# A change to a kernel

A Trainium2 kernel in Tile. Each change is traced through the code before it is run; then its result is given, and at the end why.

## The inputs

From the reference program:

~~~python
D_MODEL = 2048
BATCH = 1
SEQ = 256
DEPTH = 2
N_MEM = 256
GRID_W = 64
HEAD_DIM = 128
MIX_WIDTH = D_MODEL
MEM_HEADS = 4
MEM_WIDTH = MEM_HEADS * HEAD_DIM
TOK_WIDTH = MIX_WIDTH - MEM_WIDTH
CHUNK = 128
A_GROUPS = TOK_WIDTH // HEAD_DIM
A_GROUP_DIM = HEAD_DIM
Q_HEADS = TOK_WIDTH // HEAD_DIM
KV_HEADS = 4
Q_PER_KV = Q_HEADS // KV_HEADS
KV_WIDTH = KV_HEADS * HEAD_DIM
Q_BLOCK = 128
ROPE_THETA = 10000.0
ROPE_PAIRS = HEAD_DIM // 4
D_FF = ((8 * D_MODEL // 3 + 255) // 256) * 256
N_MIXERS = 2
N_A = (DEPTH + 1) // 2
N_B = DEPTH // 2
EPS = 1e-6
kernel_name = "hybrid_gmlp_axial_gqa_memory_encoder"
_drawn_inputs = setup_inputs
def setup_inputs(seed: int = 0) -> dict:
    key = jax.random.key(seed)
    ks = jax.random.split(key, 20)
    f32 = jnp.float32
    def nrm(k, shape, fan_in):
        return jax.random.normal(k, shape, f32) * (fan_in ** -0.5)
    def gain(k, shape):
        return 1.0 + 0.02 * jax.random.normal(k, shape, f32)
    return {
        "x": jax.random.normal(ks[0], (BATCH, SEQ, D_MODEL), f32),
        "mem": jax.random.normal(ks[1], (BATCH, N_MEM, D_MODEL), f32),
        "g_mix": gain(ks[2], (DEPTH, D_MODEL)),
        "g_ffn": gain(ks[3], (DEPTH, D_MODEL)),
        "w_in_a": nrm(ks[4], (N_A, D_MODEL, 2 * TOK_WIDTH + MEM_WIDTH), D_MODEL),
        "g_v_a": gain(ks[5], (N_A, TOK_WIDTH)),
        "w_spatial": nrm(ks[6], (N_A, A_GROUPS, CHUNK, CHUNK), CHUNK),
        "b_spatial": 0.02 * jax.random.normal(ks[7], (N_A, A_GROUPS, CHUNK), f32),
        "w_in_b": nrm(ks[8], (N_B, D_MODEL, TOK_WIDTH + 2 * KV_WIDTH + MEM_WIDTH), D_MODEL),
        "g_q_b": gain(ks[9], (N_B, HEAD_DIM)),
        "g_k_b": gain(ks[10], (N_B, HEAD_DIM)),
        "g_mem": gain(ks[11], (DEPTH, D_MODEL)),
        "w_mem_kv": nrm(ks[12], (DEPTH, D_MODEL, 2 * MEM_WIDTH), D_MODEL),
        "g_mq": gain(ks[13], (DEPTH, HEAD_DIM)),
        "g_mk": gain(ks[14], (DEPTH, HEAD_DIM)),
        "w_out": nrm(ks[15], (DEPTH, MIX_WIDTH, D_MODEL), MIX_WIDTH),
        "w_gate_up": nrm(ks[16], (DEPTH, D_MODEL, 2 * D_FF), D_MODEL),
        "w_down": nrm(ks[17], (DEPTH, D_FF, D_MODEL), D_FF),
    }
def setup_inputs(seed=0):
    import zlib
    import numpy as np
    out = dict(_drawn_inputs(seed))
    spreads = {}
    factors = {'g_mix': 3.162,
     'g_ffn': 3.025,
     'g_v_a': 4.681,
     'b_spatial': 4.845,
     'g_q_b': 8.0,
     'g_k_b': 8.0,
     'g_mem': 8.0,
     'g_mq': 8.0,
     'g_mk': 8.0}
    for name, (base, spread) in spreads.items():
        noise = np.random.default_rng([zlib.crc32(name.encode()), seed]).standard_normal(out[name].shape)
        drawn = base * np.exp(spread * noise) if base else spread * noise
        out[name] = __import__('jax').numpy.asarray(drawn.astype(out[name].dtype))
    for name, factor in factors.items():
        out[name] = (out[name] * factor).astype(out[name].dtype)
    return out
~~~

## The kernel

This version passes the check below.

~~~python
from contextlib import ExitStack
import numpy as np
import concourse.bass as bass
import concourse.tile as tile
from concourse import mybir
from concourse.masks import make_identity
from concourse._compat import with_exitstack
F32 = mybir.dt.float32
F32R = mybir.dt.float32r
AF = mybir.ActivationFunctionType
ALU = mybir.AluOpType
AX = mybir.AxisListType
P = 128
D = 2048
S = 256
DEPTH = 2
HD = 128
TOK = 1536
MEMW = 512
DFF = 5632
GRID_W = 64
ROPE_THETA = 10000.0
EPS = 1e-6
NB = 512
NT = S // P
KD = D // P
KC2 = 2
KC4 = 4
class Parts:
    def __init__(self):
        self.ap = {}
    def put(self, kc, t, hi, lo):
        self.ap[kc, t] = (hi, lo)
    def get(self, kc, t):
        return self.ap[kc, t]
@with_exitstack
def encoder(ctx: ExitStack, tc: tile.TileContext, x, mem, g_mix, g_ffn, w_in_a, g_v_a, w_spatial, b_spatial,
            w_in_b, g_q_b, g_k_b, g_mem, w_mem_kv, g_mq, g_mk, w_out, w_gate_up, w_down, rope_c, rope_s, out):
    nc = tc.nc
    PS = bass.MemoryType.PSUM
    const = ctx.enter_context(tc.tile_pool(name="const", bufs=1))
    xp = ctx.enter_context(tc.tile_pool(name="xp", bufs=1))
    hp = ctx.enter_context(tc.tile_pool(name="hp", bufs=16))
    ap_ = ctx.enter_context(tc.tile_pool(name="ap", bufs=44))
    wp = ctx.enter_context(tc.tile_pool(name="wp", bufs=4))
    kp = ctx.enter_context(tc.tile_pool(name="kp", bufs=2))
    sp = ctx.enter_context(tc.tile_pool(name="sp", bufs=4))
    dram = ctx.enter_context(tc.tile_pool(name="dram", bufs=1, space=bass.MemoryType.DRAM))
    psa = ctx.enter_context(tc.tile_pool(name="psa", bufs=4, space=PS))
    psm = ctx.enter_context(tc.tile_pool(name="psm", bufs=4, space=PS))
    uid = [0]
    def nm(s):
        uid[0] += 1
        return f"{s}_{uid[0]}"
    def big(dt=F32):
        return ap_.tile([P, NB], dt, tag="a", name=nm("a"))
    def small(n, long=False):
        return sp.tile([P, n], F32, tag=f"{'r' if long else 's'}{n}", name=nm(f"s{n}"), bufs=8 if long else 6)
    def misc():
        return psm.tile([P, NB], F32, tag="m", name=nm("m"))
    def v4(a):
        return a.rearrange("p (c n) -> p c n", n=P)
    def bcast4(col):
        return col.unsqueeze(2).to_broadcast([P, 4, P])
    junk = kp.tile([P, NB], F32, name="junk", bufs=1)
    clock = [0]
    queue = []
    def later(delay, fn):
        queue.append((clock[0] + delay, len(queue), fn))
    def tick():
        clock[0] += 1
        run_due(clock[0])
    def run_due(until):
        while True:
            due = sorted(q for q in queue if q is not None and q[0] <= until)
            if not due:
                return
            queue[due[0][1]] = None
            due[0][2]()
    def flush():
        run_due(1 << 30)
    ident = const.tile([P, P], F32, name="ident")
    make_identity(nc, ident)
    mhalf = const.tile([P, 8], F32, name="mhalf")
    nc.gpsimd.memset(mhalf, -0.5)
    X = [[xp.tile([P, NB], F32, name=f"x_{t}_{j}") for j in range(4)] for t in range(NT)]
    def load_x(t, j):
        nc.sync.dma_start(X[t][j], x[0, t * P:(t + 1) * P, j * NB:(j + 1) * NB])
    gst, gcol = {}, {}
    def load_gain(kind, g):
        gst[kind] = const.tile([32, P], F32, name=f"gst_{kind}")
        nc.scalar.dma_start(gst[kind], g.rearrange("l (c p) -> (l c) p", p=P))
    def gain_columns(kind):
        gcol[kind] = const.tile([P, 32], F32, name=f"gcol_{kind}")
        gps = misc()
        nc.tensor.transpose(gps[:, :32], gst[kind], ident[:32, :32])
        nc.vector.tensor_copy(gcol[kind], gps[:, :32])
    def gslice(kind, l):
        return gcol[kind][:, 16 * l:16 * l + 16]
    load_gain("mix", g_mix)
    nc.scalar.activation(junk[:, :8], mhalf, AF.Square)
    load_x(0, 0)
    gain_columns("mix")
    bst = const.tile([12, P], F32, name="bst")
    bcol = const.tile([P, 12], F32, name="bcol")
    rc = const.tile([P, NT, P], F32, name="rc")
    rs = const.tile([P, NT, P], F32, name="rs")
    ghead = {}
    def load_head_gain(key, src, scale=None):
        t = const.tile([P, P], F32, name=f"gh_{key}")
        nc.scalar.dma_start(t, src.partition_broadcast(P))
        if scale is not None:
            nc.gpsimd.tensor_scalar(t, t, scale, 0.0, ALU.mult, ALU.add)
        ghead[key] = t
    def load_rest_of_constants():
        load_gain("mem", g_mem)
        load_gain("ffn", g_ffn)
        nc.scalar.dma_start(bst, b_spatial[0])
        for l in range(DEPTH):
            load_head_gain(f"mq{l}", g_mq[l], HD ** -0.5)
            load_head_gain(f"mk{l}", g_mk[l])
        load_head_gain("q", g_q_b[0], HD ** -0.5)
        load_head_gain("k", g_k_b[0])
        nc.scalar.dma_start(rc, rope_c.rearrange("(t p) d -> p t d", p=P))
        nc.scalar.dma_start(rs, rope_s.rearrange("(t p) d -> p t d", p=P))
    def columns():
        gain_columns("mem")
        gain_columns("ffn")
        bps = misc()
        nc.tensor.transpose(bps[:, :12], bst, ident[:12, :12])
        nc.vector.tensor_copy(bcol, bps[:, :12])
    def rsqrt_mean(ss, n, width, r=None):
        m = small(n)
        nc.gpsimd.tensor_scalar(m, ss, 1.0 / width, EPS, ALU.mult, ALU.add)
        if r is None:
            r = small(n, long=True)
        nc.gpsimd.tensor_tensor(r, m, mhalf[:, :n], ALU.pow)
        return r
    def split(src, pool, tag, shape):
        hi = pool.tile(shape, F32R, tag=tag, name=nm("hi"))
        lo = pool.tile(shape, F32R, tag=tag, name=nm("lo"))
        nc.scalar.copy(hi, src)
        nc.vector.tensor_tensor(lo, src, hi.bitcast(F32), ALU.subtract)
        return hi, lo
    def matmul3(out, a, b, start, stop):
        nc.tensor.matmul(out, lhsT=a[0], rhs=b[0], start=start, stop=False)
        nc.tensor.matmul(out, lhsT=a[1], rhs=b[0], start=False, stop=False)
        nc.tensor.matmul(out, lhsT=a[0], rhs=b[1], start=False, stop=stop)
    def transpose4(src, dst):
        for c in range(4):
            nc.tensor.transpose(dst[:, c * P:(c + 1) * P], src[:, c * P:(c + 1) * P], ident)
    def square_sum(src, out):
        nc.scalar.activation(junk, src, AF.Square, accum_out=out)
    def norm_piece(src, t, j, g, parts, pool, tag):
        tp = misc()
        transpose4(src, tp)
        gained(tp, t, j, g, parts, pool, tag)
        return tp
    def gained(tp, t, j, g, parts, pool, tag):
        hi = pool.tile([P, 4, P], F32R, tag=tag, name=nm("hi"))
        lo = pool.tile([P, 4, P], F32R, tag=tag, name=nm("lo"))
        for c in range(4):
            gc = g[:, 4 * j + c:4 * j + c + 1]
            nc.scalar.activation(hi[:, c, :], v4(tp)[:, c, :], AF.Copy, scale=gc)
            nc.vector.scalar_tensor_tensor(lo[:, c, :], v4(tp)[:, c, :], gc, hi[:, c, :].bitcast(F32), ALU.mult,
                                           ALU.subtract)
            parts.put(4 * j + c, t, hi[:, c, :], lo[:, c, :])
    class Norm:
        def __init__(self):
            self.ss = [small(4, long=True) for _ in range(NT)]
        def add(self, src, t, j):
            square_sum(src, self.ss[t][:, j:j + 1])
        def finish(self, out=(None, None)):
            self.r = []
            for t in range(NT):
                tot = small(1)
                nc.vector.tensor_reduce(tot, self.ss[t], AX.X, ALU.add)
                self.r.append(rsqrt_mean(tot, 1, D, out[t]))
    class Linear:
        def __init__(self, parts, w, n0, nk=KD):
            self.parts, self.w, self.n0, self.left, self.first, self.raw = parts, w, n0, nk, True, {}
            self.acc = [psa.tile([P, NB], F32, tag="acc", name=nm("acc")) for _ in range(NT)]
        def fetch(self, k0, n):
            raw = wp.tile([P, KC4, NB], F32, tag="raw", name=nm("raw"), bufs=3)
            src = self.w[k0 * P:(k0 + n) * P, self.n0:self.n0 + NB]
            nc.sync.dma_start(raw[:, :n], src.rearrange("(c p) n -> p c n", p=P))
            self.raw[k0] = raw
        def run(self, units):
            for k0, n in units:
                if k0 not in self.raw:
                    self.fetch(k0, n)
                raw = self.raw.pop(k0)
                for s in range(0, n, KC2):
                    m = min(KC2, n - s)
                    rw = raw[:, s:s + m]
                    whi = wp.tile([P, KC2, NB], F32R, tag="whi", name=nm("whi"))[:, :m]
                    wlo = wp.tile([P, KC2, NB], F32R, tag="wlo", name=nm("wlo"), bufs=3)[:, :m]
                    nc.scalar.copy(whi, rw)
                    nc.vector.tensor_tensor(wlo, rw, whi.bitcast(F32), ALU.subtract)
                    self.left -= m
                    for t in range(NT):
                        for c in range(m):
                            matmul3(self.acc[t], self.parts.get(k0 + s + c, t), (whi[:, c, :], wlo[:, c, :]),
                                    self.first and c == 0, self.left == 0 and c == m - 1)
                    self.first = False
                    tick()
            return self.acc
    kd = [(k, KC4) for k in range(0, KD, KC4)]
    def linear(parts, w, n0, units=kd, nk=KD):
        return Linear(parts, w, n0, nk).run(units)
    def head_norm(acc, r, gain, rope=False):
        ss = small(8)
        for t in range(NT):
            for h in range(4):
                hs = slice(h * P, (h + 1) * P)
                nc.scalar.activation(junk[:, hs], acc[t][:, hs], AF.Square, scale=r[t],
                                     accum_out=ss[:, 4 * t + h:4 * t + h + 1])
        rh = rsqrt_mean(ss, 8, HD)
        res = []
        for t in range(NT):
            rr = small(4)
            nc.vector.tensor_scalar(rr, rh[:, 4 * t:4 * t + 4], r[t], None, ALU.mult)
            qn = big()
            for h in range(4):
                hs = slice(h * P, (h + 1) * P)
                nc.vector.scalar_tensor_tensor(qn[:, hs], acc[t][:, hs], rr[:, h:h + 1], gain, ALU.mult, ALU.mult)
            if rope:
                q5 = qn.rearrange("p (n a h e) -> p n a h e", a=2, h=2, e=32)
                t1 = big()
                nc.vector.tensor_tensor(v4(t1), v4(qn), rc[:, t, :].unsqueeze(1).to_broadcast([P, 4, P]), ALU.mult)
                t2 = big()
                t25 = t2.rearrange("p (n a h e) -> p n a h e", a=2, h=2, e=32)
                rs4 = rs[:, t, :].rearrange("p (a h e) -> p a h e", h=2, e=32)
                for h in range(2):
                    nc.vector.tensor_tensor(t25[:, :, :, h, :], q5[:, :, :, 1 - h, :],
                                            rs4[:, :, h, :].unsqueeze(1).to_broadcast([P, 4, 2, 32]), ALU.mult)
                nc.vector.tensor_tensor(t1, t1, t2, ALU.add)
                qn = t1
            res.append(qn)
        return res
    def heads_T(qn):
        hi = [ap_.tile([P, 2, S], F32R, tag="a", name=nm("hi")) for _ in range(2)]
        lo = [ap_.tile([P, 2, S], F32R, tag="a", name=nm("lo")) for _ in range(2)]
        for t in range(NT):
            ts = slice(t * P, (t + 1) * P)
            tp = misc()
            transpose4(qn[t], tp)
            for pr in range(2):
                src = v4(tp)[:, 2 * pr:2 * pr + 2, :]
                nc.scalar.copy(hi[pr][:, :, ts], src)
                nc.vector.tensor_tensor(lo[pr][:, :, ts], src, hi[pr][:, :, ts].bitcast(F32), ALU.subtract)
        return hi, lo
    def attend(qn, waits, keys, values, kv_of, kc0, parts):
        st = {}
        def head(p, h):
            return p[0][h // 2][:, h % 2, :], p[1][h // 2][:, h % 2, :]
        def queries():
            st["qT"] = heads_T(qn)
        def scores(pr):
            for h in (2 * pr, 2 * pr + 1):
                kp_ = head(keys(), kv_of(h))
                qp_ = head(st["qT"], h)
                sc = misc()
                for t in range(NT):
                    ts = slice(t * P, (t + 1) * P)
                    matmul3(sc[:, t * S:(t + 1) * S], (qp_[0][:, ts], qp_[1][:, ts]), kp_, True, True)
                nmx = small(2)
                nc.vector.tensor_reduce(nmx, sc.rearrange("p (t k) -> p t k", t=NT), AX.X, ALU.max, negate=True)
                pe = big()
                sm = small(2)
                for t in range(NT):
                    nc.scalar.activation(pe[:, t * S:(t + 1) * S], sc[:, t * S:(t + 1) * S], AF.Exp,
                                         bias=nmx[:, t:t + 1], accum_out=sm[:, t:t + 1])
                rcp = small(2)
                nc.vector.reciprocal(rcp, sm)
                for t in range(NT):
                    nc.vector.tensor_scalar(pe[:, t * S:(t + 1) * S], pe[:, t * S:(t + 1) * S], rcp[:, t:t + 1], None,
                                            ALU.mult)
                st["p", h] = pe
        def turn(pr):
            for h in (2 * pr, 2 * pr + 1):
                pn = st["p", h]
                pt = misc()
                for t in range(NT):
                    for kc in range(2):
                        nc.tensor.transpose(pt[:, kc * S + t * P:kc * S + (t + 1) * P],
                                            pn[:, t * S + kc * P:t * S + (kc + 1) * P], ident)
                st["t", h] = split(pt, ap_, "a", [P, NB])
        def weigh(pr):
            V = values()
            po = misc()
            for hh in range(2):
                h = 2 * pr + hh
                kv = kv_of(h)
                phi, plo = st["t", h]
                for kc in range(2):
                    vhi, vlo = V[kc]
                    vs, ks = slice(kv * P, (kv + 1) * P), slice(kc * S, (kc + 1) * S)
                    matmul3(po[:, hh * S:(hh + 1) * S], (vhi[:, vs], vlo[:, vs]), (phi[:, ks], plo[:, ks]),
                            kc == 0, kc == 1)
            hi, lo = split(po.rearrange("p (h s) -> p h s", h=2), ap_, "a", [P, 2, S])
            for hh in range(2):
                for t in range(NT):
                    ts = slice(t * P, (t + 1) * P)
                    parts.put(kc0 + 2 * pr + hh, t, hi[:, hh, ts], lo[:, hh, ts])
        later(waits[0], queries)
        for wait, f in zip(waits[1:], (scores, turn, weigh)):
            for pr in range(2):
                later(wait + pr, lambda f=f, pr=pr: f(pr))
    def scaled(acc, r):
        res = []
        for t in range(NT):
            hi = big(F32R)
            lo = big(F32R)
            nc.scalar.activation(hi, acc[t], AF.Copy, scale=r[t])
            nc.vector.scalar_tensor_tensor(lo, acc[t], r[t], hi.bitcast(F32), ALU.mult, ALU.subtract)
            res.append((hi, lo))
        return res
    memT = [[dram.tile([P, NB], F32, name=f"memT_{t}_{j}") for j in range(4)] for t in range(NT)]
    mem_r = [const.tile([P, 1], F32, name=f"mem_r{t}") for t in range(NT)]
    class Memory:
        def __init__(self, l):
            self.l, self.parts, self.r = l, Parts(), mem_r
            if l == 0:
                self.norm = Norm()
        def prep(self, delay, apart):
            def load(j, t):
                m = big()
                src = memT[t][j] if self.l else mem[0, t * P:(t + 1) * P, j * NB:(j + 1) * NB]
                nc.sync.dma_start(m, src)
                later(2, lambda: piece(m, j, t))
            def piece(m, j, t):
                g = gslice("mem", self.l)
                if self.l:
                    gained(m, t, j, g, self.parts, ap_, "a")
                    return
                tp = norm_piece(m, t, j, g, self.parts, ap_, "a")
                raw = big()
                nc.scalar.copy(raw, tp)
                nc.sync.dma_start(memT[t][j], raw)
                self.norm.add(m, t, j)
                if (j, t) == (3, NT - 1):
                    self.norm.finish(self.r)
            for j in range(4):
                for t in range(NT):
                    later(delay + apart * (NT * j + t), lambda j=j, t=t: load(j, t))
        def keys(self):
            acc = linear(self.parts, w_mem_kv[self.l], 0)
            kn = head_norm(acc, self.r, ghead[f"mk{self.l}"])
            def turn():
                self.kT = heads_T(kn)
            later(4, turn)
        def values(self):
            self.V = scaled(linear(self.parts, w_mem_kv[self.l], NB), self.r)
        def attend(self, acc, r, parts):
            attend(head_norm(acc, r, ghead[f"mq{self.l}"]), (4, 13, 17, 19), lambda: self.kT, lambda: self.V, lambda h: h,
                   TOK // P, parts)
    def add_residual(acc, j, norm, g, parts):
        def turn(t):
            norm_piece(X[t][j], t, j, g, parts, hp, "h")
            norm.add(X[t][j], t, j)
            if j == 3 and t == NT - 1:
                norm.finish()
        for t in range(NT):
            nc.vector.tensor_tensor(X[t][j], acc[t], X[t][j], ALU.add)
            later(1 + t, lambda t=t: turn(t))
    hT = Parts()
    norm = Norm()
    for l in range(DEPTH):
        cat = Parts()
        m = Memory(l)
        if l == 0:
            w = w_in_a[0]
            v = [[None] * 3 for _ in range(NT)]
            sb = [[None] * 3 for _ in range(NT)]
            ssv = [small(3, long=True) for _ in range(NT)]
            rv = [None] * NT
            wsT = [None] * 3
            gv = [None] * 3
            def load_spatial(i):
                a = big()
                nc.sync.dma_start(v4(a), w_spatial[0, 4 * i:4 * i + 4].rearrange("g t s -> t g s"))
                gv[i] = big()
                nc.scalar.dma_start(gv[i], g_v_a[0, i * NB:(i + 1) * NB].partition_broadcast(P))
                later(2, lambda: turn_spatial(i, a))
            def turn_spatial(i, a):
                tp = misc()
                transpose4(a, tp)
                wsT[i] = big()
                nc.scalar.copy(wsT[i], tp)
            def gate_rms(t):
                tot = small(1)
                nc.vector.tensor_reduce(tot, ssv[t], AX.X, ALU.add)
                rv[t] = rsqrt_mean(tot, 1, TOK)
                for c in range(3):
                    nc.vector.scalar_tensor_tensor(v[t][c], v[t][c], rv[t], gv[c], ALU.mult, ALU.mult)
            def gate(t, c):
                sps = misc()
                for g in range(4):
                    gs = slice(g * P, (g + 1) * P)
                    nc.tensor.matmul(sps[:, gs], lhsT=wsT[c][:, gs], rhs=v[t][c][:, gs], start=True, stop=True)
                sb[t][c] = big()
                nc.vector.tensor_tensor(v4(sb[t][c]), v4(sps), bcast4(bcol[:, 4 * c:4 * c + 4]), ALU.add)
            def turn_u(us, t, c):
                tp = misc()
                transpose4(us, tp)
                hi, lo = split(v4(tp), ap_, "a", [P, 4, P])
                for i in range(4):
                    cat.put(4 * c + i, t, hi[:, i, :], lo[:, i, :])
            def first_piece(j):
                for t in range(NT):
                    norm_piece(X[t][j], t, j, gslice("mix", 0), hT, hp, "h")
            def first_squares(j):
                for t in range(NT):
                    norm.add(X[t][j], t, j)
            lin = Linear(hT, w, TOK)
            lin.fetch(0, 1)
            load_x(1, 0)
            lin.fetch(1, 1)
            first_piece(0)
            lin.run([(0, 1)])
            for t in range(NT):
                load_x(t, 1)
            lin.run([(1, 1), (2, 2)])
            first_piece(1)
            for j in range(1, 4):
                lin.run([(4 * j, KC2)])
                if j < 3:
                    for t in range(NT):
                        load_x(t, j + 1)
                lin.run([(4 * j + 2, KC2)])
                if j < 3:
                    first_piece(j + 1)
            for j in range(4):
                first_squares(j)
            load_rest_of_constants()
            norm.finish()
            acc = lin.acc
            m.prep(1, 1)
            for i in range(3):
                later(10 + i, lambda i=i: load_spatial(i))
            later(0, columns)
            for c in range(3):
                if c:
                    acc = linear(hT, w, TOK + c * NB)
                for t in range(NT):
                    v[t][c] = big()
                    nc.scalar.activation(v[t][c], acc[t], AF.Gelu, scale=norm.r[t])
                    square_sum(v[t][c], ssv[t][:, c:c + 1])
            for t in range(NT):
                gate_rms(t)
                for c in range(3):
                    later(3 + 3 * t + c, lambda t=t, c=c: gate(t, c))
            m.attend(linear(hT, w, 2 * TOK), norm.r, cat)
            m.keys()
            m.values()
            for c in range(3):
                acc = linear(hT, w, c * NB)
                for t in range(NT):
                    u = big()
                    nc.scalar.activation(u, acc[t], AF.Gelu, scale=norm.r[t])
                    nc.vector.tensor_tensor(u, u, sb[t][c], ALU.mult)
                    later(1 + t, lambda u=u, t=t, c=c: turn_u(u, t, c))
        else:
            w = w_in_b[0]
            own = {}
            m.prep(20, 2)
            acc = linear(hT, w, TOK)
            kn = head_norm(acc, norm.r, ghead["k"], True)
            def turn_k(kn=kn):
                own["k"] = heads_T(kn)
            later(7, turn_k)
            own["v"] = scaled(linear(hT, w, TOK + MEMW), norm.r)
            for c in range(3):
                acc = linear(hT, w, c * NB)
                attend(head_norm(acc, norm.r, ghead["q"], True), (7, 8, 10, 12), lambda: own["k"], lambda: own["v"],
                       lambda h, c=c: (4 * c + h) // 3, 4 * c, cat)
            m.attend(linear(hT, w, TOK + 2 * MEMW), norm.r, cat)
            m.keys()
            m.values()
        hF = Parts()
        norm = Norm()
        units = kd if l else [(12, KC4), (0, KC4), (4, KC4), (8, KC4)]
        for j in range(4):
            add_residual(linear(cat, w_out[l], j * NB, units), j, norm, gslice("ffn", l), hF)
        aT = Parts()
        def turn_a(a, t, f):
            tp = misc()
            transpose4(a, tp)
            hi, lo = split(v4(tp), ap_, "a", [P, 4, P])
            for i in range(4):
                aT.put(4 * f + i, t, hi[:, i, :], lo[:, i, :])
        for f in range(DFF // NB):
            acc = linear(hF, w_gate_up[l], f * NB)
            sg = []
            for t in range(NT):
                a = kp.tile([P, NB], F32, tag="sg", name=nm("sg"), bufs=2)
                nc.scalar.activation(a, acc[t], AF.Silu, scale=norm.r[t])
                sg.append(a)
            acc = linear(hF, w_gate_up[l], DFF + f * NB)
            for t in range(NT):
                nc.vector.scalar_tensor_tensor(sg[t], acc[t], norm.r[t], sg[t], ALU.mult, ALU.mult)
                later(1 + t, lambda a=sg[t], t=t, f=f: turn_a(a, t, f))
        hT = Parts()
        norm = Norm()
        units = [(k, KC4) for k in range(0, DFF // P, KC4)]
        for j in range(4):
            acc = linear(aT, w_down[l], j * NB, units, DFF // P)
            if l < DEPTH - 1:
                add_residual(acc, j, norm, gslice("mix", l + 1), hT)
            else:
                for t in range(NT):
                    parts = 2 if j == 3 and t == NT - 1 else 1
                    for i in range(parts):
                        cs = slice(i * NB // parts, (i + 1) * NB // parts)
                        nc.vector.tensor_tensor(X[t][j][:, cs], acc[t][:, cs], X[t][j][:, cs], ALU.add)
                        eng = nc.scalar if i else nc.sync
                        eng.dma_start(out[0, t * P:(t + 1) * P, j * NB + cs.start:j * NB + cs.stop], X[t][j][:, cs])
    flush()
def rope_tables():
    n = HD // 4
    rows, cols = np.divmod(np.arange(S), GRID_W)
    freqs = np.float32(ROPE_THETA) ** (-np.arange(n, dtype=np.float32) / np.float32(n))
    ar = rows.astype(np.float32)[:, None] * freqs
    ac = cols.astype(np.float32)[:, None] * freqs
    c = np.concatenate([np.cos(ar), np.cos(ar), np.cos(ac), np.cos(ac)], axis=-1)
    s = np.concatenate([-np.sin(ar), np.sin(ar), -np.sin(ac), np.sin(ac)], axis=-1)
    return c.astype(np.float32), s.astype(np.float32)
_INS = ["x", "mem", "g_mix", "g_ffn", "w_in_a", "g_v_a", "w_spatial", "b_spatial", "w_in_b", "g_q_b", "g_k_b",
        "g_mem", "w_mem_kv", "g_mq", "g_mk", "w_out", "w_gate_up", "w_down"]
def kernel(**inputs):
    import concourse.bacc as bacc
    from concourse.bass_utils import run_bass_kernel_spmd
    nc = bacc.Bacc("TRN2", target_bir_lowering=False, num_devices=1)
    given = {name: np.ascontiguousarray(inputs[name]) for name in _INS}
    given["rope_c"], given["rope_s"] = rope_tables()
    arrays, args = {}, []
    for name, a in given.items():
        arrays[f"in_{name}"] = a
        args.append(nc.dram_tensor(f"in_{name}", a.shape, mybir.dt.from_np(a.dtype), kind="ExternalInput").ap())
    args.append(nc.dram_tensor("out_0", (1, S, D), F32, kind="ExternalOutput").ap())
    with tile.TileContext(nc, schedule_with_timeline_sim=True) as tc:
        encoder(tc, *args)
    res = run_bass_kernel_spmd(nc, [arrays], core_ids=[0])
    return res.results[0]["out_0"]
~~~

## The check

Each version is built for the chip and then run in the instruction-level simulator with its race detector on. The run must end, and the outputs must be finite and agree with the reference within bounds. A version can fail by a data race, a semaphore race, a deadlock, NaN or inf, wrong values, a read of memory that it has not written, or a refusal by the build. The simulator fills memory that was never written with NaN and refuses most reads of bytes that still belong to an earlier tile. Tile gives a tile its slot at its first write; tiles of one tag take their slots in the order in which the code first writes them, while other ready work may be reordered; a deadlock over slots is found when the kernel is built.

## Change 1, to the kernel above

~~~diff
--- before.py
+++ after.py
@@ -26,9 +26,12 @@
 KD = D // P
 KC2 = 2
 KC4 = 4
+MIX_TILES = 36
+FFN_TILES = 24
+W_TILES = 6
 class Parts:
     def __init__(self):
-        self.ap = {}
+        self.ap, self.whole = {}, {}
     def put(self, kc, t, hi, lo):
         self.ap[kc, t] = (hi, lo)
     def get(self, kc, t):
@@ -41,19 +44,19 @@
     const = ctx.enter_context(tc.tile_pool(name="const", bufs=1))
     xp = ctx.enter_context(tc.tile_pool(name="xp", bufs=1))
     hp = ctx.enter_context(tc.tile_pool(name="hp", bufs=16))
-    ap_ = ctx.enter_context(tc.tile_pool(name="ap", bufs=44))
-    wp = ctx.enter_context(tc.tile_pool(name="wp", bufs=4))
+    wp = ctx.enter_context(tc.tile_pool(name="wp", bufs=W_TILES))
     kp = ctx.enter_context(tc.tile_pool(name="kp", bufs=2))
     sp = ctx.enter_context(tc.tile_pool(name="sp", bufs=4))
     dram = ctx.enter_context(tc.tile_pool(name="dram", bufs=1, space=bass.MemoryType.DRAM))
     psa = ctx.enter_context(tc.tile_pool(name="psa", bufs=4, space=PS))
     psm = ctx.enter_context(tc.tile_pool(name="psm", bufs=4, space=PS))
+    room = {}
     uid = [0]
     def nm(s):
         uid[0] += 1
         return f"{s}_{uid[0]}"
-    def big(dt=F32):
-        return ap_.tile([P, NB], dt, tag="a", name=nm("a"))
+    def big(dt=F32, shape=None):
+        return room["p"].tile(shape or [P, NB], dt, tag="a", name=nm("a"))
     def small(n, long=False):
         return sp.tile([P, n], F32, tag=f"{'r' if long else 's'}{n}", name=nm(f"s{n}"), bufs=8 if long else 6)
     def misc():
@@ -136,9 +139,9 @@
             r = small(n, long=True)
         nc.gpsimd.tensor_tensor(r, m, mhalf[:, :n], ALU.pow)
         return r
-    def split(src, pool, tag, shape):
-        hi = pool.tile(shape, F32R, tag=tag, name=nm("hi"))
-        lo = pool.tile(shape, F32R, tag=tag, name=nm("lo"))
+    def split(src, shape):
+        hi = big(F32R, shape)
+        lo = big(F32R, shape)
         nc.scalar.copy(hi, src)
         nc.vector.tensor_tensor(lo, src, hi.bitcast(F32), ALU.subtract)
         return hi, lo
@@ -151,20 +154,23 @@
             nc.tensor.transpose(dst[:, c * P:(c + 1) * P], src[:, c * P:(c + 1) * P], ident)
     def square_sum(src, out):
         nc.scalar.activation(junk, src, AF.Square, accum_out=out)
-    def norm_piece(src, t, j, g, parts, pool, tag):
+    def norm_piece(src, t, j, g, parts, keep):
         tp = misc()
         transpose4(src, tp)
-        gained(tp, t, j, g, parts, pool, tag)
+        gained(tp, t, j, g, parts, keep)
         return tp
-    def gained(tp, t, j, g, parts, pool, tag):
-        hi = pool.tile([P, 4, P], F32R, tag=tag, name=nm("hi"))
-        lo = pool.tile([P, 4, P], F32R, tag=tag, name=nm("lo"))
+    def kept(dt, shape):
+        return hp.tile(shape, dt, tag="h", name=nm("h"))
+    def gained(tp, t, j, g, parts, keep):
+        hi = keep(F32R, [P, 4, P])
+        lo = keep(F32R, [P, 4, P])
         for c in range(4):
             gc = g[:, 4 * j + c:4 * j + c + 1]
             nc.scalar.activation(hi[:, c, :], v4(tp)[:, c, :], AF.Copy, scale=gc)
             nc.vector.scalar_tensor_tensor(lo[:, c, :], v4(tp)[:, c, :], gc, hi[:, c, :].bitcast(F32), ALU.mult,
                                            ALU.subtract)
             parts.put(4 * j + c, t, hi[:, c, :], lo[:, c, :])
+        parts.whole[j, t] = hi, lo
     class Norm:
         def __init__(self):
             self.ss = [small(4, long=True) for _ in range(NT)]
@@ -176,6 +182,12 @@
                 tot = small(1)
                 nc.vector.tensor_reduce(tot, self.ss[t], AX.X, ALU.add)
                 self.r.append(rsqrt_mean(tot, 1, D, out[t]))
+    def halves(raw, n):
+        hi = wp.tile([P, KC2, NB], F32R, tag="whi", name=nm("whi"))[:, :n]
+        lo = wp.tile([P, KC2, NB], F32R, tag="wlo", name=nm("wlo"))[:, :n]
+        nc.scalar.copy(hi, raw)
+        nc.vector.tensor_tensor(lo, raw, hi.bitcast(F32), ALU.subtract)
+        return [(hi[:, c, :], lo[:, c, :]) for c in range(n)]
     class Linear:
         def __init__(self, parts, w, n0, nk=KD):
             self.parts, self.w, self.n0, self.left, self.first, self.raw = parts, w, n0, nk, True, {}
@@ -192,15 +204,11 @@
                 raw = self.raw.pop(k0)
                 for s in range(0, n, KC2):
                     m = min(KC2, n - s)
-                    rw = raw[:, s:s + m]
-                    whi = wp.tile([P, KC2, NB], F32R, tag="whi", name=nm("whi"))[:, :m]
-                    wlo = wp.tile([P, KC2, NB], F32R, tag="wlo", name=nm("wlo"), bufs=3)[:, :m]
-                    nc.scalar.copy(whi, rw)
-                    nc.vector.tensor_tensor(wlo, rw, whi.bitcast(F32), ALU.subtract)
+                    parts = halves(raw[:, s:s + m], m)
                     self.left -= m
                     for t in range(NT):
                         for c in range(m):
-                            matmul3(self.acc[t], self.parts.get(k0 + s + c, t), (whi[:, c, :], wlo[:, c, :]),
+                            matmul3(self.acc[t], self.parts.get(k0 + s + c, t), parts[c],
                                     self.first and c == 0, self.left == 0 and c == m - 1)
                     self.first = False
                     tick()
@@ -208,6 +216,87 @@
     kd = [(k, KC4) for k in range(0, KD, KC4)]
     def linear(parts, w, n0, units=kd, nk=KD):
         return Linear(parts, w, n0, nk).run(units)
+    def activation_sums(a):
+        res = []
+        for c in (0, 2):
+            q = big(F32, [P, 4, P])
+            nc.vector.tensor_tensor(q[:, 0], a[1][:, c], a[1][:, c + 1], ALU.subtract)
+            nc.vector.tensor_tensor(q[:, 2], a[1][:, c], a[0][:, c], ALU.subtract)
+            nc.vector.tensor_tensor(q[:, 1], a[0][:, c], q[:, 0], ALU.subtract)
+            nc.vector.tensor_tensor(q[:, 3], a[0][:, c + 1], q[:, 1], ALU.subtract)
+            hi, lo = split(q, [P, 4, P])
+            res.append([(hi[:, i, :], lo[:, i, :]) for i in range(4)])
+        return res
+    class Pair:
+        def __init__(self, parts, sums, w, na, nb, order, fast):
+            self.parts, self.sums, self.w, self.na, self.nb = parts, sums, w, na, nb
+            self.order, self.fast, self.bank, self.part = order, fast, {}, {}
+            last = [i for i in order if i in fast][-1]
+            rest = [i for i in order if i not in fast]
+            for i in order:
+                raw = self.fetch(i)
+                (self.seven if i in fast else self.eight)(i, raw)
+                if i == last:
+                    self.inner()
+            self.outer(bool(rest))
+        def fetch(self, i):
+            raw = wp.tile([P, KC4, NB], F32, tag="raw", name=nm("raw"), bufs=3)
+            rows = slice(2 * i * P, (2 * i + 2) * P)
+            for cut, n0 in ((slice(1, 3), self.na), (slice(0, 4, 3), self.nb)):
+                nc.sync.dma_start(raw[:, cut], self.w[rows, n0:n0 + NB].rearrange("(c p) n -> p c n", p=P))
+            return raw
+        def add(self, name, a, b, i):
+            if name not in self.bank:
+                self.bank[name] = misc() if name in (1, 5, 6, 7) else psa.tile([P, NB], F32, tag="acc", name=nm("acc"))
+                self.part[name] = 0
+            some = len([x for x in self.order if x in self.fast])
+            many = len(self.order) - some
+            of = {1: some, 5: some, 6: some, 7: some, 8: 2 * many}.get(name, some + 2 * many)
+            self.part[name] += 1
+            matmul3(self.bank[name], a, b, self.part[name] == 1, self.part[name] == of)
+        def seven(self, i, raw):
+            T = room["p"].tile([P, KC4, NB], F32, tag="T", name=nm("T"), bufs=2)
+            nc.vector.tensor_tensor(T[:, 0:2], raw[:, 1:4:2], raw[:, 0:1].to_broadcast([P, 2, NB]), ALU.add)
+            nc.vector.tensor_tensor(T[:, 2], T[:, 0], raw[:, 3], ALU.add)
+            nc.vector.tensor_tensor(T[:, 3], T[:, 2], raw[:, 2], ALU.add)
+            W = halves(raw[:, 1:3], 2) + halves(raw[:, 3:4], 1)
+            V = halves(T[:, 0:2], 2) + halves(T[:, 2:4], 2)
+            get, (q5, s2, q7, q3) = self.parts.get, self.sums[i]
+            k0, k1 = 2 * i, 2 * i + 1
+            inner = [(1, get(k0, 0), W[0]), (5, q5, V[0]), (7, q7, V[1]), (6, s2, V[2])]
+            outer = [(2, get(k1, 0), W[1]), (3, q3, W[2]), (4, get(k1, 1), V[3])]
+            if self.bank:
+                inner, outer = inner[:1] + outer[:2], inner[1:] + outer[2:]
+            for some in (inner, outer):
+                for name, a, b in some:
+                    self.add(name, a, b, i)
+                tick()
+        def eight(self, i, raw):
+            w01, w00, w10, w11 = halves(raw[:, 0:2], 2) + halves(raw[:, 2:4], 2)
+            get, k0, k1 = self.parts.get, 2 * i, 2 * i + 1
+            for t, names in ((0, (2, 3)), (1, (4, 8))):
+                for name, pair in zip(names, ((w00, w10), (w01, w11))):
+                    self.add(name, get(k0, t), pair[0], i)
+                    self.add(name, get(k1, t), pair[1], i)
+                tick()
+        def inner(self):
+            b = self.bank
+            tmp = [room["p"].tile([P, NB], F32, tag=f"e{i}", name=nm("e"), bufs=1) for i in range(4)]
+            e, v, f, y = tmp
+            nc.scalar.copy(e, b[1])
+            nc.vector.tensor_tensor(v, b[6], e, ALU.subtract)
+            nc.vector.tensor_tensor(f, b[5], v, ALU.add)
+            nc.vector.tensor_tensor(v, b[7], v, ALU.add)
+            nc.vector.tensor_tensor(y, b[7], f, ALU.add)
+            self.tmp = tmp
+        def outer(self, rest):
+            b, (e, v, f, y) = self.bank, self.tmp
+            nc.vector.tensor_tensor(e, b[2], e, ALU.add)
+            nc.vector.tensor_tensor(v, b[4], v, ALU.subtract)
+            nc.vector.tensor_tensor(f, b[3], f, ALU.add)
+            if rest:
+                nc.vector.tensor_tensor(y, b[8], y, ALU.add)
+            self.out = [[e, f], [v, y]]
     def head_norm(acc, r, gain, rope=False):
         ss = small(8)
         for t in range(NT):
@@ -239,8 +328,8 @@
             res.append(qn)
         return res
     def heads_T(qn):
-        hi = [ap_.tile([P, 2, S], F32R, tag="a", name=nm("hi")) for _ in range(2)]
-        lo = [ap_.tile([P, 2, S], F32R, tag="a", name=nm("lo")) for _ in range(2)]
+        hi = [big(F32R, [P, 2, S]) for _ in range(2)]
+        lo = [big(F32R, [P, 2, S]) for _ in range(2)]
         for t in range(NT):
             ts = slice(t * P, (t + 1) * P)
             tp = misc()
@@ -285,7 +374,7 @@
                     for kc in range(2):
                         nc.tensor.transpose(pt[:, kc * S + t * P:kc * S + (t + 1) * P],
                                             pn[:, t * S + kc * P:t * S + (kc + 1) * P], ident)
-                st["t", h] = split(pt, ap_, "a", [P, NB])
+                st["t", h] = split(pt, [P, NB])
         def weigh(pr):
             V = values()
             po = misc()
@@ -298,7 +387,7 @@
                     vs, ks = slice(kv * P, (kv + 1) * P), slice(kc * S, (kc + 1) * S)
                     matmul3(po[:, hh * S:(hh + 1) * S], (vhi[:, vs], vlo[:, vs]), (phi[:, ks], plo[:, ks]),
                             kc == 0, kc == 1)
-            hi, lo = split(po.rearrange("p (h s) -> p h s", h=2), ap_, "a", [P, 2, S])
+            hi, lo = split(po.rearrange("p (h s) -> p h s", h=2), [P, 2, S])
             for hh in range(2):
                 for t in range(NT):
                     ts = slice(t * P, (t + 1) * P)
@@ -332,9 +421,9 @@
             def piece(m, j, t):
                 g = gslice("mem", self.l)
                 if self.l:
-                    gained(m, t, j, g, self.parts, ap_, "a")
+                    gained(m, t, j, g, self.parts, big)
                     return
-                tp = norm_piece(m, t, j, g, self.parts, ap_, "a")
+                tp = norm_piece(m, t, j, g, self.parts, big)
                 raw = big()
                 nc.scalar.copy(raw, tp)
                 nc.sync.dma_start(memT[t][j], raw)
@@ -357,7 +446,7 @@
                    TOK // P, parts)
     def add_residual(acc, j, norm, g, parts):
         def turn(t):
-            norm_piece(X[t][j], t, j, g, parts, hp, "h")
+            norm_piece(X[t][j], t, j, g, parts, kept)
             norm.add(X[t][j], t, j)
             if j == 3 and t == NT - 1:
                 norm.finish()
@@ -367,6 +456,8 @@
     hT = Parts()
     norm = Norm()
     for l in range(DEPTH):
+        scope = ExitStack()
+        room["p"] = scope.enter_context(tc.tile_pool(name=f"mix{l}", bufs=MIX_TILES, reuse_waits="tile"))
         cat = Parts()
         m = Memory(l)
         if l == 0:
@@ -404,12 +495,12 @@
             def turn_u(us, t, c):
                 tp = misc()
                 transpose4(us, tp)
-                hi, lo = split(v4(tp), ap_, "a", [P, 4, P])
+                hi, lo = split(v4(tp), [P, 4, P])
                 for i in range(4):
                     cat.put(4 * c + i, t, hi[:, i, :], lo[:, i, :])
             def first_piece(j):
                 for t in range(NT):
-                    norm_piece(X[t][j], t, j, gslice("mix", 0), hT, hp, "h")
+                    norm_piece(X[t][j], t, j, gslice("mix", 0), hT, kept)
             def first_squares(j):
                 for t in range(NT):
                     norm.add(X[t][j], t, j)
@@ -483,39 +574,63 @@
         units = kd if l else [(12, KC4), (0, KC4), (4, KC4), (8, KC4)]
         for j in range(4):
             add_residual(linear(cat, w_out[l], j * NB, units), j, norm, gslice("ffn", l), hF)
-        aT = Parts()
-        def turn_a(a, t, f):
-            tp = misc()
-            transpose4(a, tp)
-            hi, lo = split(v4(tp), ap_, "a", [P, 4, P])
-            for i in range(4):
-                aT.put(4 * f + i, t, hi[:, i, :], lo[:, i, :])
-        for f in range(DFF // NB):
-            acc = linear(hF, w_gate_up[l], f * NB)
-            sg = []
+        room.pop("p")
+        scope.close()
+        scope = ExitStack()
+        room["p"] = scope.enter_context(tc.tile_pool(name=f"ffn{l}", bufs=FFN_TILES, reuse_waits="tile"))
+        fast = [0, 1, 2, 3]
+        slow = [4, 5, 6, 7]
+        sums = {}
+        def feature_sums(j):
+            whole = []
             for t in range(NT):
-                a = kp.tile([P, NB], F32, tag="sg", name=nm("sg"), bufs=2)
-                nc.scalar.activation(a, acc[t], AF.Silu, scale=norm.r[t])
-                sg.append(a)
-            acc = linear(hF, w_gate_up[l], DFF + f * NB)
-            for t in range(NT):
-                nc.vector.scalar_tensor_tensor(sg[t], acc[t], norm.r[t], sg[t], ALU.mult, ALU.mult)
-                later(1 + t, lambda a=sg[t], t=t, f=f: turn_a(a, t, f))
+                hi, lo = hF.whole[j, t]
+                a = big(F32, [P, 4, P])
+                nc.vector.tensor_tensor(a, hi.bitcast(F32), lo.bitcast(F32), ALU.add)
+                whole.append(a)
+            sums[2 * j], sums[2 * j + 1] = activation_sums(whole)
+        later(2, lambda: feature_sums(0))
+        later(4, lambda: feature_sums(1))
         hT = Parts()
-        norm = Norm()
-        units = [(k, KC4) for k in range(0, DFF // P, KC4)]
-        for j in range(4):
-            acc = linear(aT, w_down[l], j * NB, units, DFF // P)
-            if l < DEPTH - 1:
-                add_residual(acc, j, norm, gslice("mix", l + 1), hT)
-            else:
-                for t in range(NT):
-                    parts = 2 if j == 3 and t == NT - 1 else 1
-                    for i in range(parts):
-                        cs = slice(i * NB // parts, (i + 1) * NB // parts)
-                        nc.vector.tensor_tensor(X[t][j][:, cs], acc[t][:, cs], X[t][j][:, cs], ALU.add)
-                        eng = nc.scalar if i else nc.sync
-                        eng.dma_start(out[0, t * P:(t + 1) * P, j * NB + cs.start:j * NB + cs.stop], X[t][j][:, cs])
+        next_norm = Norm()
+        chunks = [range(0, 4), range(4, 8), range(8, 11)]
+        for chunk in chunks:
+            aT = Parts()
+            def turn_a(a, t, f, aT=aT):
+                tp = misc()
+                transpose4(a, tp)
+                hi, lo = split(v4(tp), [P, 4, P])
+                for i in range(4):
+                    aT.put(4 * f + i, t, hi[:, i, :], lo[:, i, :])
+            for f in chunk:
+                order = slow + fast if f == 0 else fast + slow
+                g = Pair(hF, sums, w_gate_up[l], f * NB, DFF + f * NB, order, fast)
+                for t in range(NT):
+                    a = kp.tile([P, NB], F32, tag="sg", name=nm("sg"), bufs=2)
+                    nc.scalar.activation(a, g.out[t][0], AF.Silu, scale=norm.r[t])
+                    nc.vector.scalar_tensor_tensor(a, g.out[t][1], norm.r[t], a, ALU.mult, ALU.mult)
+                    wait = 3 if f == chunk[-1] else 2 * len(fast) + 3
+                    later(wait + t, lambda a=a, t=t, f=f: turn_a(a, t, f))
+            units = [(4 * f, KC4) for f in chunk]
+            last = chunk is chunks[-1]
+            for j in range(4):
+                acc = linear(aT, w_down[l], j * NB, units, KC4 * len(chunk))
+                if not last:
+                    for t in range(NT):
+                        nc.vector.tensor_tensor(X[t][j], acc[t], X[t][j], ALU.add)
+                elif l < DEPTH - 1:
+                    add_residual(acc, j, next_norm, gslice("mix", l + 1), hT)
+                else:
+                    for t in range(NT):
+                        parts = 2 if j == 3 and t == NT - 1 else 1
+                        for i in range(parts):
+                            cs = slice(i * NB // parts, (i + 1) * NB // parts)
+                            nc.vector.tensor_tensor(X[t][j][:, cs], acc[t][:, cs], X[t][j][:, cs], ALU.add)
+                            eng = nc.scalar if i else nc.sync
+                            eng.dma_start(out[0, t * P:(t + 1) * P, j * NB + cs.start:j * NB + cs.stop], X[t][j][:, cs])
+        norm = next_norm
+        room.pop("p")
+        scope.close()
     flush()
 def rope_tables():
     n = HD // 4
~~~

### Trace

1. The diff in order.
 - Constants 36, 24 and 6. `Parts.whole` is new.
 - Pool `ap` (44 slots) goes. `wp` defaults to 6 slots, so `wlo` rises from 3 and `whi` from 4.
 - `big(dt, shape)` draws tag "a" from `room["p"]`. `split`, `gained`, `heads_T` follow it; `kept` serves `hp`.
 - `halves` makes `whi`/`wlo`. `Pair` uses four psm banks (1,5,6,7), four psa banks (2,3,4,8), tag T (2 slots), tags e0..e3.
 - `mix{l}` and `ffn{l}` pools open and close each layer. The down projection runs in three chunks, adding into `X`.

2. Does SBUF still hold it? Bytes per partition:
 - const: 512+32+1536+384+512+64+1024+1024+3072+64 = 8224.
 - xp 16384, hp 32768, kp 2048+4096 = 6144.
 - sp: four s tags of 6 and four r tags of 8, 56 slots of 32 = 1792.
 - wp: raw 24576, whi 24576, wlo 24576 = 73728.
 - mix: 36·2048 = 73728. ffn: 24·2048+2·8192+4·2048 = 73728.
 - Total 212768 against about 208 KiB, the usable size in the Trainium skill's SBUF page. It fits by a narrow margin. PSUM is 4+4 banks.

3. Is the seven-product algebra right? Let A11,A12 be t=0 at k0,k1 and A21,A22 be t=1. The fetch gives raw1=B11, raw2=B21, raw0=B12, raw3=B22. The sums are q5=A21−A22, s2=A11−A21+A22, q7=A21−A11, q3=A12−s2. T is B11+B12, B22+B12, S=B11+B12+B22, S+B21.
 - `v` = P6−P1 = A11(B12+B22)−A21·S+A22·S. Adding P7 leaves −A21B11+A22·S; P4 minus that is A21B11+A22B21, which is C21.
 - `f` = P5+v = A11B12+A11B22−A21B22+A22B22. Adding P3 gives A11B12+A12B22 = C12.
 - `y` = P7+f = A21B12+A22B22 = C22. `e` = P1+P2 = C11.
 All four match `[[e, f], [v, y]]`.

4. Do the eight-product blocks land in the right banks? `w01, w00, w10, w11` are raw0..raw3. Bank 2 receives C11, 3 C12, 4 C21, 8 C22. Bank 4 enters `v` with a plus sign, so C21 is whole. Counts: bank 1 has 4 groups, banks 2,3,4 have 4+8=12, bank 8 has 8; start and stop fall on the first and last. Each product owns a whole bank, so no start flag clears another's written bits.

5. Can a delayed transpose take a psm slot while `Pair` holds all four? For f=1 the fast blocks span ticks 1..8 and `inner` is emitted after tick 8. `turn_a` of f=0 is due at ticks 11 and 12, past it. For f=0 slow goes first; the residual turns come at ticks 1 and 2, before any `misc` of the Pair. A chunk's last f waits 3 and 4 ticks, inside the down linear. No turn lands in the window.

6. Are reads prepared in time? `feature_sums` runs at ticks 2 and 4 and fast blocks start after tick 8. Slow blocks 6 and 7 need k=12..15 after tick 4; these come at ticks 1,2. In the three-f chunk the last unit starts after 4 ticks and both `aT` puts are done by tick 4. In the four-f chunks it starts after 6. `next_norm.finish` runs at tick 2 of the following linear, before `norm.r` is read. `turn_a` is rebound per chunk, but nothing is pending over that boundary.

7. Do 24 ffn slots suffice? The sums keep 2·4 = 8 tiles; a four-f chunk keeps 4·2·2 = 16. That is 24 exactly. The `whole` and `q` temporaries die during f=0, before any `aT` tile.

8. Do 36 mix slots suffice in layer 0? At tick 36: memory parts 16, sb 6, query halves 4, kn 2, kT 4 = 32. Values at tick 40 give about 30 before the memory parts go. This closes.

9. Layer 1 is tighter. At tick 43: own k and v 8, memory 16, cat 4, probabilities' halves 8, next qn 2 = 38, above 36. Does it lock? The `pe` tile of h=3 is freed by its PE transposes into psm, which need no tag "a" slot. The split of h=3 alone then waits. `weigh(0)` reads h=0,1, whose halves exist; its `po` takes a free psm bank behind one held `pt`. Its matmuls free four tiles. The ready work is independent and may run ahead, so the wait ends.

10. The later squeezes in layer 1:
 - Tick 47: 34 live plus qT 4. The transposes free both qn, leaving 36.
 - Tick 48: pe of h=0 lacks a slot. Scores of h=0 and h=1 both reach psm and free qT pair 0. The memory head's qn then waits for scores(1), which frees qT pair 1 and own k; its two held psa banks leave two for `keys`.
 - Tick 52: the memory qT's last two tiles wait. `weigh(1)` needs a third psm bank beside two `tp`, and frees t and v tiles.
 - Tick 60: kT reaches 36; the scores at 61 free four.
 No circular wait appears.

11. Are the new operands legal? Each `inner`/`outer` op has one PSUM input, the other in SBUF; VectorE allows one. GpSimd touches none of it. The F32R operands of `Pair` come from `gained`, `halves` or `split`. The `raw[:, 0:1].to_broadcast` and stepped slices move along the free dimension only. The DMA destination 0,3 steps in dim 1, inside the partition.

12. Do reused tiles survive? `halves` is called four times per fast block against 6 slots. The e tags have one slot; their previous contents are read by Silu and the multiply before the next `inner` in code order, and Tile orders that. `sg` of f is read at ticks 11,12, before the next `sg`. `X` takes partial sums from two chunks, then the final add. No mix tile is read in the ffn scope: `hF` lives in `hp`, 16 tiles.

13. Weighing: algebra, bank counts, tick order and bytes close. The riskiest access is layer 1's tag "a" at tick 43, where demand is 38 for 36; the line that closes it is `weigh` reading `st["t", h]` of the earlier pair, ready regardless. A slot deadlock and the narrow SBUF margin remain the smaller chances. The forecast is a pass.

Verdict before the run: it passes the check (chance of passing: 77 in 100).

### Result

The version passed the check.

## Why change 1 passed

A near version deadlocked:

~~~text
DeadlockException: Deadlock detected!
Tile a_887_4432 (needed by I-4434, InstTensorTensor from kernel.py::146) is waiting for a slot of tag 'a' of pool 'ffn0' (bufs=23); all of that tag's slots are held by a_552_2925, a_553_2926, a_555_2934, a_556_2935, a_565_2982, a_566_2983, a_568_2991, a_569_2992, a_693_3520, a_694_3521, a_696_3541, a_697_3542, a_773_3881, a_774_3882, a_776_3902, a_777_3903, a_853_4242, a_854_4243, a_856_4263, a_857_4264, a_881_4406, a_882_4407, a_886_4431.
[cut]
~~~

From that version to this one:

~~~diff
--- before.py
+++ after.py
@@ -27,6 +27,6 @@
 KC2 = 2
 KC4 = 4
-MIX_TILES = 34
-FFN_TILES = 23
+MIX_TILES = 36
+FFN_TILES = 24
 W_TILES = 6
 class Parts:
~~~

The likeliest place to break is the 24-slot tag "a" of the `ffn` pool. `activation_sums` leaves four `split` pairs, 8 tiles, which every later `Pair` of the layer reads. A chunk of four f keeps 4·2·2 = 16 more in `aT`, read by all four down linears. So 8 + 16 = 24, and `FFN_TILES = 24` holds them exactly. The `whole` and `q` temporaries die during f = 0, before any `aT` tile is written.

The near version had 23. Its message lists 23 held tiles. Eight run from a_552 to a_569, likely the sums. Twelve belong to f = 0, 1 and 2, two are the halves of f = 3, t = 0, and a_886 is the `hi` of t = 1. Tile a_887, the `lo` of that split, finds no slot. The last down unit needs it, the `aT` tiles stay held until the down linears have read them, and the next chunk needs the sums. That closes the cycle.

The rule comes from the message and the settled slot behaviour: a tile needs a slot at its first write, and a held slot returns only after its tile's last access. The near diff also raises `MIX_TILES` from 34 to 36. The message names only `ffn0`, and 34 with 24 is not run. The build found this deadlock, so no program reached a chip.

The trace in hindsight. The forecast was right. Step 7 decided it: "keeps 4·2·2 = 16. That is 24 exactly", the count the near message confirms tile by tile. Recounted, the SBUF total is 212768 bytes of about 208 KiB, and bank counts are 4, 12 and 8. Step 9 is false in its count, and steps 10 and 13 carry it on. `(4 * c + h) // 3` never gives 0 or 1 after h = 1 of c = 1, so the first pair of own k tiles has its last reader at tick 40. Own k and v then hold 6 tiles, not 8, and the demand at tick 43 is 36 for 36 slots; at tick 47 it is 32 plus qT 4, and at tick 48 the `pe` of h = 0 has a slot. The demand of 38 comes at tick 51, which the trace does not list: own v 4, memory 16, cat 8, probabilities' halves 8 and the memory head's qn 2. The same way out holds there, because `weigh(0)` at tick 52 reads halves that exist. Step 13 ranked the mix pool as the riskiest place, while the run of the near version broke in `ffn0`, which step 7 had closed with no slot to spare. The result settles the doubts about a mix-pool lock and the narrow SBUF margin for the build and simulator. Steps 9 and 10 rested on independent work running ahead while a split waits, which the given scheduling rule allows.

To carry over. When a shared tile pool is cut into per-phase pools, count for each tag the tiles kept across the whole phase plus those kept until the chunk's last consumer has read them, including the last `lo` half, and compare the sum with `bufs`.
